# A change to a kernel

A Trainium2 kernel in raw Bass. Each change is traced through the code before it is run; then its result is given, and at the end why.

## The inputs

From the reference program:

~~~python
D_MODEL = 1024
BATCH = 1
SEQ = 512
DEPTH = 2
HEAD_DIM = 64
BLOCK = 128
DIFF_HEADS = 6
DIFF_QK_DIM = HEAD_DIM // 2
DIFF_V_DIM = HEAD_DIM
DIFF_WIDTH = DIFF_HEADS * DIFF_V_DIM
GMLP_GROUPS = 4
GMLP_GROUP_DIM = 64
GMLP_WIDTH = GMLP_GROUPS * GMLP_GROUP_DIM
CHUNK = 128
SWA_HEADS = 6
SWA_KV_HEADS = 2
SWA_GROUP = SWA_HEADS // SWA_KV_HEADS
SWA_WIDTH = SWA_HEADS * HEAD_DIM
WINDOW = 128
MIX_WIDTH = DIFF_WIDTH + GMLP_WIDTH + SWA_WIDTH
IN_SIZES = (DIFF_HEADS * 2 * DIFF_QK_DIM, DIFF_HEADS * 2 * DIFF_QK_DIM, DIFF_WIDTH,
            GMLP_WIDTH, GMLP_WIDTH,
            SWA_WIDTH, SWA_KV_HEADS * HEAD_DIM, SWA_KV_HEADS * HEAD_DIM)
IN_WIDTH = 384 + 384 + 384 + 256 + 256 + 384 + 128 + 128
D_FF = ((-(-8 * D_MODEL // 3) + 255) // 256) * 256
PLE_DIM = 256
N_ATTN_HEADS = DIFF_HEADS + SWA_HEADS
ALIBI_MAX_EXP = 8.0
EPS = 1e-6
NEG_INF = -1e30
RET_HEADS = 4
RET_DK = 128
RET_DV = 128
RET_CHUNK = 128
RET_THETA = 10000.0
DIL_HEADS = 8
DIL_DH = 64
def setup_inputs(seed=0):
    out = dict(first_inputs(seed))
    for name, value in second_inputs(seed + 1).items():
        if name != "x":
            out[name + "_2"] = value
    return out
def setup_inputs(seed=0):
    import zlib
    import numpy as np
    out = dict(_drawn_inputs(seed))
    spreads = {}
    factors = {'lam_q2': 6.723,
     'gmlp_ln_b': 4.587,
     'swa_sinks': 5.18,
     'g_ple_gate': 3.877,
     'ffn_pre_norm_2': 4.539,
     'gla_b_a_2': 5.654,
     'ffn_post_norm_2': 4.741}
    for name, (base, spread) in spreads.items():
        noise = np.random.default_rng([zlib.crc32(name.encode()), seed]).standard_normal(out[name].shape)
        drawn = base * np.exp(spread * noise) if base else spread * noise
        out[name] = __import__('jax').numpy.asarray(drawn.astype(out[name].dtype))
    for name, factor in factors.items():
        out[name] = (out[name] * factor).astype(out[name].dtype)
    return out
~~~

## The kernel

This version passes the check below. Parts that the changes do not touch are left out, as marked.

~~~python
import math
from contextlib import ExitStack
import numpy as np
import concourse.bass as bass
from concourse import mybir
F32 = mybir.dt.float32
F32R = mybir.dt.float32r
I32 = mybir.dt.int32
ACT = mybir.ActivationFunctionType
ALU = mybir.AluOpType
AX = mybir.AxisListType
P = 128
D = 1024
S = 512
KT = D // P
TB = S // P
# ... lines 17 to 20 left out
RING = 4
UNIT = 8 * P
DIFF_H, SWA_H, DIL_H, RET_H, GLA_H = 6, 6, 8, 4, 4
GLA_CHUNK = 64
GLA_DV = 256
AQ, AK, AV, BU, BV, CQ, CK, CV = 0, 3, 6, 9, 11, 13, 16, 17
# ... lines 27 to 32 left out
OUT, MISC = 5, 7
# ... lines 34 to 59 left out
        self.n, self.u0, self.e0, self.m0, self.moving = n, u0, e0, m0, moving
def plan():
    u, e, m, out = 0, len(LIN), 0, {}
    for name, n, banks, moving in linears():
# ... lines 64 to 67 left out
    at, n = {}, 0
# ... lines 69 to 75 left out
        at[name] = n
# ... lines 77 to 82 left out
def program(nc, x_in, p_in, weights, cols_in, gmlp_in, dist_in, ident_in, rotary_in,
            ret_dil_in, gla_in, wa2_in, y_out):
    lin, UNITS = plan()
    col_at, NCOL = column_layout()
    with ExitStack() as ctx:
        def sb(name, shape, dt=F32):
            return ctx.enter_context(nc.sbuf_tensor(name, shape, dt))
        def sem(name):
            return ctx.enter_context(nc.semaphore(name))
        x = sb("x", [P, KT, S])
        mvh = sb("mvh", [P, KT, S], F32R)
        mvl = sb("mvl", [P, KT, S], F32R)
        big = sb("big", [P, 28, S])
# ... lines 96 to 99 left out
        tab = sb("tab", [P, 2560])
        scr = sb("scr", [P, 10, S])
        cols = sb("cols", [P, NCOL])
        ident = sb("ident", [P, P])
# ... lines 104 to 107 left out
        g1, u1, s1 = scr[:, 0:2, :], scr[:, 2:4, :], scr[:, 4:6, :]
# ... lines 109 to 115 stand in the diff
            return scr[:, 3:10:3, :] if e else scr[:, 0:3, :]
        def diff_squares(t):
            return scr[:, 6, :] if t < 2 else big[:, 21, :]
        def window_cat(part, b):
            return part[:, 5:8, b * P:(b + 1) * P]
        diff_out = [big[:, 18 + t, :] for t in range(3)]
# ... lines 122 to 124 left out
        neg_max, row_sum = small[:, 48:64], small[:, 64:80]
        inv = small[:, 80:96]
        lam_s = small[:, 96:104]
# ... lines 128 to 130 left out
        osum, orstd, o_v, o_t = (small[:, 320 + 8 * i:328 + 8 * i] for i in range(4))
        norm_stats = diag[:, 0, 0:96]
        neg_sinks = small[:, 144:144 + SWA_H]
        sink_c = small[:, 160:168]
        decay = small[:, 168:200]
        var4, rstd4, neg_half = small[:, 128:132], small[:, 132:136], small[:, 136:137]
        diff_max, diff_sum = small[:, 256:264], small[:, 352:400]
        rec2, ratio = small[:, 300:304], small[:, 304:308]
        gvar = small[:, 308:312]
        ret_vars = small[:, 232:248]
        banks = [ctx.enter_context(nc.psum_tensor(f"bank{i}", [P, 512], F32)) for i in range(8)]
# ... lines 142 to 146 left out
        w_hi_ready, w_lo_ready, lo_by_dve = sem("w_hi_ready"), sem("w_lo_ready"), sem("lo_by_dve")
        unit_done, half_done = sem("unit_done"), sem("half_done")
        mv_free, mixed_free, mix_in_free = sem("mv_free"), sem("mixed_free"), sem("mix_in_free")
        out_done, last_out = sem("out_done"), sem("last_out")
        bank_free = sem("bank_free")
        mv_hi, mv_lo = sem("mv_hi"), sem("mv_lo")
# ... lines 153 to 163 left out
        vt_done, vt_copied = sem("vt_done"), sem("vt_copied")
        dil_scores, dil_scaled, dil_exp = sem("dil_scores"), sem("dil_scaled"), sem("dil_exp")
# ... lines 166 to 185 stand in the diff
        ret_var, ret_rstd, ret_shift = sem("ret_var"), sem("ret_rstd"), sem("ret_shift")
# ... lines 187 to 194 left out
        def ge(eng, s, v):
            if not isinstance(v, int) or v > 0:
                eng.wait_ge(s, v)
        def unit_loop(eng, n, body, tail=0):
# ... lines 199 to 215 left out
        def col(name, k=0, n=1):
            return cols[:, col_at[name] + k:col_at[name] + k + n]
# ... lines 218 to 229 left out
        class Group:
            def __init__(self, n):
# ... lines 232 to 239 left out
                self.banks = SCORE if self.diff else SCORE[0:2]
        DIFF_GROUPS = SWA_GROUPS = TB * 3
        GROUPS = [Group(n) for n in range(DIFF_GROUPS + SWA_GROUPS)]
# ... lines 243 to 250 stand in the diff
            last = 8 * (s - 8) - 1
            UNIT_SLOT[s] = max(n for n in range(SLOTS) if FIRST[n] <= last and sum(WORK[n]))
            UNIT_EARLY[s] = last < FIRST[UNIT_SLOT[s]] + WORK[UNIT_SLOT[s]][0]
        PLACE = {m: s for s, m in enumerate(A_TILES)}
        VT_SLOT = {3: 3, 4: 4, 13: 5}
# ... lines 256 to 271 stand in the diff
            return TB * l + b
        def pair(p):
            return GROUPS[p // 2], p % 2
# ... lines 275 to 283 left out
        def home_free(eng, l, p):
            g, e = pair(p)
            if g.diff and g.t:
# ... lines 287 to 294 stand in the diff
            if g.diff:
# ... lines 296 to 300 left out
        def sum_of(g, c):
            at = sum_at(g, c)
            return (diff_sum if g.diff else row_sum)[:, at:at + 1]
# ... lines 304 to 331 left out
        VT = {"a0": ([AV, AV + 1, AV + 2, BV, BV + 1, CV], 0), "a1": ([AV, AV + 1, AV + 2, BV, BV + 1, CV], 6),
# ... lines 333 to 342 left out
        DIRECT = {"final": KT - 1}
# ... lines 344 to 407 left out
        block = ctx.enter_context(nc.Block())
# ... lines 409 to 432 left out
        def _(pool):
# ... lines 434 to 458 left out
            chain = Chain(pool, pool_chain)
            def sub_norm(l, t):
# ... lines 461 to 488 stand in the diff
                    if UNIT_SLOT[s] == n:
                        splits(L.u0 + s + RING + 1)
                if n == 6:
# ... lines 492 to 508 stand in the diff
                i, m = s - 4, B_TILES[s]
                pool.wait_ge(bank_free, lin["b_mix_in0"].e0 + s + 1)
                nc.gpsimd.tensor_tensor(big[:, m, :], big[:, m, :], swapped[:, i % 2, :], ALU.add).then_inc(rotated, 1)
# ... lines 512 to 579 left out
            for l in range(LAYERS):
                a, out = lin[f"a_in{l}"], lin[f"a_out{l}"]
                if l == 0:
# ... lines 583 to 586 left out
                    splits(4)
# ... lines 588 to 594 stand in the diff
                    add_squares(f"a_out{l}", k, min(k + 1, SPLIT_FROM - 1))
# ... lines 596 to 633 left out
        def _(act):
# ... lines 635 to 713 left out
                def moved(k):
                    act.wait_ge(x_ready, XIN[name] + k + 1)
                    nc.scalar.activation(mvh[:, k, :], x[:, k, :], ACT.Copy, scale=col(f"b_post{l}", k)).then_inc(mv_hi, 1)
# ... lines 717 to 738 left out
            def ffn_out(name, in_name, tail=0):
# ... lines 740 to 748 left out
                if name[0] == "a":
                    l = int(name[-1])
                    act.wait_ge(p_loaded, 16 * (l + 1))
                    nc.scalar.activation(mvh[:, 4:6, :], y[:, 0:2, :], ACT.Copy).then_inc(p_hi, 1)
# ... lines 753 to 755 left out
                unit_loop(act, FT - 4, body)
# ... lines 757 to 769 stand in the diff
                def exps(p):
# ... lines 771 to 773 left out
                    nc.scalar.activation(e, e, ACT.Exp, scale=-1.0, bias=neg_max[:, at:at + 1],
                                         accum_out=row_sum[:, at:at + 1]).then_inc(dil_exp, 1)
                def copy_pt(p):
                    w = (dil_pair(p)[0] + 1) * P
                    act.wait_ge(dil_pt, p + 1)
                    if p >= 2:
                        act.wait_ge(dil_pv, p - 1)
                    nc.scalar.activation(ptile[:, p % 2, 0:w], banks[(0, 6)[p % 2]][:, 0:w],
                                         ACT.Copy).then_inc(dil_pt_copied, 1)
# ... lines 783 to 814 left out
            def ret_high(h):
                act.wait_ge(gated_ready, 2 * LAYERS + h + 1)
                nc.scalar.activation(mvh[:, h, :], ret_gated[:, h % 2, :], ACT.Copy).then_inc(mv_hi, 1)
            def attention_slot(l, n):
# ... lines 819 to 834 stand in the diff
                    home_free(act, l, p)
# ... lines 836 to 859 stand in the diff
                        exps(g, 0)
                        turned_value()
                        copy_pt(2 * n - 2)
# ... lines 863 to 890 stand in the diff
                        after_unit(L, 0, s)
            def transposed_value(key, i, bank=None):
                tiles, n0 = VT[key]
                act.wait_ge(vt_done, n0 + i + 1)
                nc.scalar.activation(big[:, tiles[i], :], (bank or banks[6 + i % 2])[:, :],
                                     ACT.Copy).then_inc(vt_copied, 1)
# ... lines 897 to 958 left out
            for l in range(LAYERS):
# ... lines 960 to 964 left out
                for s in range(9):
                    after_unit(L, 0, s)
                    if s == 5:
                        act.wait_ge(lam_sum, l + 1)
                        nc.scalar.activation(lam_s[:, 2:4], lam_s[:, 0:2], ACT.Exp).then_inc(lam_exp, 1)
                for i in range(3):
# ... lines 971 to 977 stand in the diff
# ... lines 978 to 980 left out
                    else:
                        act.wait_ge(unit_done, L.u0 + k + 1)
                    src = banks[BACK_A[i]][:, part(half)]
                    square(f"a_out{l}", i, src)
                    nc.scalar.activation(y[:, k, part(half)], src, ACT.Copy,
                                         scale=col(f"a_post{l}", k)).then_inc(y_scaled, 1)
# ... lines 987 to 1058 left out
        def _(dve):
# ... lines 1060 to 1185 left out
            def ffn_out(name, last_up):
# ... lines 1187 to 1201 left out
                with dve.Fori(0, (FT - 6) // RING) as t:
                    for j in range(RING):
# ... lines 1204 to 1210 stand in the diff
                src, i = banks[LIN[s % 4 if s < B_DENSE else s % 2]], s - 4
                dve.wait_ge(unit_done, L.u0 + s + 1)
                if not 0 <= i < 16:
                    nc.vector.tensor_tensor(big[:, m, :], src[:, :], rstd_b[:, :], ALU.mult).then_inc(bank_free, 1)
                    return
                cos, sin, step = (2, 3, 32) if i < 8 else (0, 1, 64)
# ... lines 1217 to 1302 left out
            def retention_tail():
# ... lines 1304 to 1306 left out
                ret_centre(3)
# ... lines 1308 to 1328 stand in the diff
                    if g.diff:
                        at = c
                        ge(dve, a_exp, ITEMS * l + g.item0 - 4 + c + 1 if g.n else 0)
                        bias, slope, first = diff_dist[:, 384 - g.qb * P:896 - g.qb * P], diff_slopes[h], 3e38
                    else:
                        p = 2 * g.n + c
                        at = p % 4
                        done = g.item0 + c - 3 if p >= DIFF_PAIRS + 4 else 4 * DIFF_GROUPS
# ... lines 1337 to 1356 stand in the diff
                            evacuate(l, s)
                if n == 0:
                    dve.wait_ge(tables, 16 * (2 * l + 2))
                if n < len(GROUPS):
                    g = GROUPS[n]
                    dve.wait_ge(a_scores, len(GROUPS) * l + n + 1)
                    for c in range(g.items):
# ... lines 1364 to 1370 stand in the diff
                    nc.vector.tensor_copy(diff_out[t], banks[OUT][:, :]).then_inc(o_taken, 1)
# ... lines 1372 to 1394 stand in the diff
                    dve.wait_ge(mv_hi, moved(l, f"d{m}") + 1)
                    nc.vector.scalar_tensor_tensor(out=mvl[:, m, :], in0=diff_out[m], scalar=col(f"g_sub{l}"),
                                                   in1=mvh[:, m, :].bitcast(F32), op0=ALU.mult,
                                                   op1=ALU.subtract).then_inc(mv_lo, 1)
# ... lines 1399 to 1411 left out
                if n in MIX:
# ... lines 1413 to 1432 stand in the diff
                prod = onorm[:, 0, 0:64].rearrange("p (a c) -> p a c", c=32)
                chain(nc.vector.tensor_tensor(prod, v[:, :, 0, :], v[:, :, 1, :], ALU.mult))
                nc.vector.reduce_sum(lam_s[:, 0:2], prod, AX.X).then_inc(lam_sum, 1)
# ... lines 1436 to 1463 left out
            def gmlp_low(l, g):
                dve.wait_ge(mv_hi, moved(l, f"g{g}") + 1)
                nc.vector.tensor_tensor(mvl[:, 3 + g, :], gtmp[:, g, :], mvh[:, 3 + g, :].bitcast(F32),
                                        ALU.subtract).then_inc(mv_lo, 1)
# ... lines 1468 to 1585 left out
            for l in range(LAYERS):
# ... lines 1587 to 1589 left out
                for s in range(9):
                    if s == 5:
                        lam(l)
# ... lines 1593 to 1599 stand in the diff
                mixed = post(f"a_mix{l}")
# ... lines 1601 to 1701 left out
        def _(pe):
# ... lines 1703 to 1943 left out
            def transpose_value(key, i, bank=None):
                tiles, n0 = VT[key]
                ge(pe, vt_copied, n0 + i - 1)
                for b in range(TB):
                    last = nc.tensor.transpose((bank or banks[6 + i % 2])[:, b * P:(b + 1) * P],
                                               big[:, tiles[i], b * P:(b + 1) * P], ident[:, :])
                last.then_inc(vt_done, 1)
# ... lines 1951 to 1985 left out
                def products(half):
                    if n >= len(B_WORK):
                        return
                    n0 = B_FIRST[n] + (B_WORK[n][0] if half else 0)
                    for i in range(n0, n0 + B_WORK[n][half]):
                        s, k = B_DENSE + i // 8, i % 8
                        if k == 0:
                            pe.wait_ge(w_lo_ready, L.u0 + s + 1)
                            pe.wait_ge(bank_free, L.e0 + s - 1)
                        last = three(banks[LIN[s % 2]], (L.u0 + s) % RING, k, k, k == 0, k == 7)
                        if k == 7:
                            last.then_inc(unit_done, 1)
# ... lines 1998 to 2091 left out
            def attention_slot(l, n):
# ... lines 2093 to 2108 left out
                    last.then_inc(a_scores, 1)
# ... lines 2110 to 2121 stand in the diff
                        else:
                            pt_ready(pe, l, p - 1 if p == DIFF_PAIRS else p - 2)
# ... lines 2124 to 2126 left out
                    last.then_inc(a_pt, 1)
                def products(half):
                    n0 = FIRST[n] + (WORK[n][0] if half else 0)
# ... lines 2130 to 2136 stand in the diff
                            pe.wait_ge(bank_free, L.e0 + s - 1)
# ... lines 2138 to 2143 stand in the diff
                    pe.wait_ge(bank_free, L.e0 + AV + 3)
                    transpose_value(f"a{l}", 2, banks[4])
# ... lines 2146 to 2153 stand in the diff
                        pe.wait_ge(a_scaled, ITEMS * l + 4 * DIFF_GROUPS)
# ... lines 2155 to 2172 stand in the diff
                    products(1)
                    if n in DIFF_SPREAD:
# ... lines 2175 to 2199 stand in the diff
                    for e in range(2):
                        last = nc.tensor.matmul(banks[OUT][64 * e:64 * e + 64, :], tok(AV + t, kb, 64 * e, 64),
                                                diff_probs(e)[:, kb, :], start=(kb == 0), stop=(kb == TB - 1))
                last.then_inc(a_pv, 1)
            def diff_turn(l, t):
                pe.wait_ge(osq_ready, 3 * l + t + 1)
                if t == 2:
                    pe.wait_ge(mix_taken, 2 * l + 2)
                for b in range(TB):
                    last = nc.tensor.transpose(diff_bank(t)[:, b * P:(b + 1) * P],
                                               diff_squares(t)[:, b * P:(b + 1) * P], ident[:, :])
                last.then_inc(osq_turned, 1)
            def diff_spread(l, t):
                pe.wait_ge(orstd_wide, 3 * l + t + 1)
                for b in range(TB):
                    last = nc.tensor.transpose(diff_bank(t)[:, b * P:(b + 1) * P],
                                               diff_squares(t)[:, b * P:(b + 1) * P], ident[:, :])
                last.then_inc(orstd_spread, 1)
            def weigh_window(l, qb):
                p = DIFF_PAIRS + 6 * qb + 4
                pt_ready(pe, l, p)
# ... lines 2221 to 2230 stand in the diff
                        last = nc.tensor.matmul(banks[OUT][64 * e:64 * e + 64, 0:3 * P], tok(CV, kb0 + i, 64 * e, 64),
# ... lines 2232 to 2269 stand in the diff
                        pe.wait_ge(w_lo_ready, out.u0 + i + 1)
# ... lines 2271 to 2478 left out
    at, n = column_layout()
# ... lines 2480 to 2508 left out
    diff = -np.abs(p - (np.arange(896)[None] - 384)).astype(np.float32)
# ... lines 2510 to 2558 left out
~~~

## The check

Each version is built for the chip and then run in the instruction-level simulator with its race detector on. The run must end, and the outputs must be finite and agree with the reference within bounds. A version can fail by a data race, a semaphore race, a deadlock, NaN or inf, wrong values, a read of memory that it has not written, or a refusal by the build. The simulator fills memory that was never written with NaN and refuses most reads of bytes that still belong to an earlier tile.

## Change 1, to the kernel above

~~~diff
--- before.py
+++ after.py
@@ -109,7 +109,6 @@
         sq = scr[:, 6:10, :]
         scaled, expo = y[:, 0:4, :], y[:, 4:8, :]
         comb, ptile, onorm = scr[:, 0:2, :], scr[:, 2:4, :], scr[:, 4:6, :]
-        window_rows, window_out = scr[:, 5, 0:3 * P], scr[:, 4, 0:3 * P]
         def diff_probs(e):
             return big[:, 20 + 4 * e:24 + 4 * e, :]
         def window_probs(e):
@@ -166,20 +165,20 @@
         dil_pt, dil_pt_copied, dil_pv = sem("dil_pt"), sem("dil_pt_copied"), sem("dil_pv")
         dil_normed, dil_turned = sem("dil_normed"), sem("dil_turned")
         a_scores, a_scaled, a_exp = sem("a_scores"), sem("a_scaled"), sem("a_exp")
-        rec_ready, ratio_ready, e2_ready, probs_ready = (sem("rec_ready"), sem("ratio_ready"), sem("e2_ready"),
-                                                         sem("probs_ready"))
+        rec_ready, ratio_ready, probs_even, probs_odd = (sem("rec_ready"), sem("ratio_ready"), sem("probs_even"),
+                                                         sem("probs_odd"))
         a_pt, a_pt_act, a_pt_dve, a_pv = sem("a_pt"), sem("a_pt_act"), sem("a_pt_dve"), sem("a_pv")
         o_taken, diff_normed = sem("o_taken"), sem("diff_normed")
         osq_turned, orstd_wide, orstd_spread = sem("osq_turned"), sem("orstd_wide"), sem("orstd_spread")
-        window_rec, window_spread, window_copied = sem("window_rec"), sem("window_spread"), sem("window_copied")
+        window_rec, window_weighed = sem("window_rec"), sem("window_weighed")
+        in_row = sem("in_row")
         gvar_ready, grstd_ready, gnorm_ready = sem("gvar_ready"), sem("grstd_ready"), sem("gnorm_ready")
         mix_taken = sem("mix_taken")
         osq_sums, osq_rstd = sem("osq_sums"), sem("osq_rstd")
         pool_chain = sem("pool_chain")
-        osq_ready, onorm_ready = sem("osq_ready"), sem("onorm_ready")
+        osq_ready = sem("osq_ready")
         gated_ready, mixer_gates = sem("gated_ready"), sem("mixer_gates")
         lam_sum, lam_exp = sem("lam_sum"), sem("lam_exp")
-        sink_sum, sink_exp = sem("sink_sum"), sem("sink_exp")
         vn_ready, mixed_done = sem("vn_ready"), sem("mixed_done")
         rstd_spread, tables_scaled, rotated = sem("rstd_spread"), sem("tables_scaled"), sem("rotated")
         ret_scores, ret_decayed, ret_pv = sem("ret_scores"), sem("ret_decayed"), sem("ret_pv")
@@ -243,8 +242,8 @@
         PAIRS, DIFF_PAIRS = 2 * len(GROUPS), 2 * DIFF_GROUPS
         ITEMS = GROUPS[-1].item0 + GROUPS[-1].items
         SLOTS = len(GROUPS) + 1
-        WORK = ([(3, 3)] * 5 + [(0, 0)] + [(3, 3)] * 3 + [(0, 0)] + [(3, 3)] * 3 + [(1, 1)] * 3 + [(0, 0)] * 4
-                + [(1, 1)] * 5)
+        WORK = ([(3, 3)] * 5 + [(1, 2)] + [(3, 3)] * 3 + [(1, 2), (3, 2), (3, 2), (2, 2), (0, 0), (1, 1), (1, 1), (0, 0)]
+                + [(1, 1), (1, 0), (0, 1), (1, 1), (1, 0), (0, 1), (1, 0), (1, 0)])
         FIRST = [sum(a + b for a, b in WORK[:n]) for n in range(len(WORK) + 1)]
         UNIT_SLOT, UNIT_EARLY = {}, {}
         for s in range(9, 18):
@@ -256,16 +255,16 @@
         DIFF_PV = {5: 0, 9: 1, 13: 2}
         DIFF_SQUARE = {6: 0, 10: 1, 14: 2}
         DIFF_TURN = {6: 0, 10: 1, 15: 2}
-        DIFF_SUM = {7: 0, 11: 1, 15: 2}
-        DIFF_SPREAD = {8: 0, 12: 1, 16: 2}
-        DIFF_OUT = {16: 0, 17: 1, 18: 2}
+        DIFF_SUM = {6: 0, 10: 1, 15: 2}
+        DIFF_SPREAD = {8: 0, 12: 1, 17: 2}
+        DIFF_OUT = {14: 0, 15: 1, 19: 2}
         SWA_PV = {16: 0, 19: 1, 22: 2}
-        SWA_ON = {16: 0, 19: 1, 22: 2, 24: 3}
-        SWA_SPREAD = {17: 0, 20: 1, 23: 2}
-        SWA_OUT = {19: 0, 22: 1, 24: 2}
+        SWA_OUT = {17: 0, 20: 1, 23: 2}
         MIX = {13: 0, 14: 1}
-        GATE = {15: 0, 17: 1}
-        A_ORDER = ["d0", "g0", "d1", "d2", "g1", "w0", "w1", "w2", "w3"]
+        GATE = {15: 0, 16: 1}
+        GATE_OUT = {17: 0, 18: 1}
+        OUT_TILES = ((0, "d0"), (1, "d1"), (3, "g0"), (4, "g1"), (2, "d2"))
+        A_ORDER = ["d0", "d1", "w0", "g0", "g1", "d2", "w1", "w2", "w3"]
         def moved(l, what):
             return lin[f"a_out{l}"].m0 + A_ORDER.index(what)
         def w_block(l, b):
@@ -287,8 +286,15 @@
                 eng.wait_ge(a_pv, 7 * l + g.t)
             if not g.diff and g.qb:
                 eng.wait_ge(a_pv, 7 * l + 3 + g.qb)
+        def pt_by_act(p):
+            return p < DIFF_PAIRS or p % 2 == 0
         def pt_ready(eng, l, p):
-            eng.wait_ge(a_pt_dve if p % 2 else a_pt_act, len(GROUPS) * l + p // 2 + 1)
+            if p < DIFF_PAIRS:
+                eng.wait_ge(a_pt_act, 36 * l + p + 1)
+            elif p % 2 == 0:
+                eng.wait_ge(a_pt_act, 36 * l + DIFF_PAIRS + (p - DIFF_PAIRS) // 2 + 1)
+            else:
+                eng.wait_ge(a_pt_dve, 12 * l + (p - DIFF_PAIRS) // 2 + 1)
         def diff_bank(t):
             return banks[OUT if t < 2 else MISC]
         def max_of(g, c):
@@ -461,28 +467,33 @@
                 n = 3 * l + t
                 l1 = diff_sum[:, 16 * t:16 * t + 16:2]
                 pool.wait_ge(osq_sums, n + 1)
-                ge(pool, orstd_wide, n)
                 chain(nc.gpsimd.tensor_tensor(o_t, l1, l1, ALU.mult))
                 chain(nc.gpsimd.tensor_scalar(o_t, o_t, EPS, None, ALU.mult))
                 chain(nc.gpsimd.tensor_scalar(o_v, osum, 1.0 / 64, None, ALU.mult))
                 chain(nc.gpsimd.tensor_tensor(o_v, o_v, o_t, ALU.add))
-                nc.gpsimd.tensor_tensor(orstd, o_v, neg_half.broadcast_to([P, 8]), ALU.pow).then_inc(osq_rstd, 1)
+                chain(nc.gpsimd.tensor_tensor(orstd, o_v, neg_half.broadcast_to([P, 8]), ALU.pow))
+                nc.gpsimd.tensor_copy(diff_squares(t).rearrange("p (g d) -> p g d", d=64),
+                                      orstd.unsqueeze(2).broadcast_to([P, 8, 64])).then_inc(orstd_wide, 1)
             def attention_slot(l, n):
                 L = lin[f"a_in{l}"]
+                if n == 12:
+                    gmlp_rows(l, 1)
                 if n < DIFF_GROUPS:
                     g = GROUPS[n]
-                    for e in range(2):
-                        r = DIFF_PAIRS * l + 2 * n + e
-                        at = 2 * (n % 2) + e
-                        pool.wait_ge(rec_ready, r + 1)
-                        nc.gpsimd.tensor_scalar(ratio[:, at:at + 1], sum_of(g, 2 * e), rec2[:, at:at + 1],
-                                                lam_s[:, 4:5], ALU.mult, ALU.mult).then_inc(ratio_ready, 1)
+                    at = 2 * (n % 2) + 1
+                    pool.wait_ge(rec_ready, DIFF_GROUPS * l + n + 1)
+                    chain(nc.gpsimd.tensor_scalar(ratio[:, at:at + 1], sum_of(g, 2), rec2[:, at:at + 1],
+                                                  lam_s[:, 4:5], ALU.mult, ALU.mult))
+                    chain(nc.gpsimd.tensor_scalar(expo[:, 3, :], expo[:, 3, :], ratio[:, at:at + 1], None, ALU.mult))
+                    ge(pool, a_pt, PAIRS * l + 2 * n if n else 0)
+                    nc.gpsimd.tensor_tensor(comb[:, 1, :], expo[:, 2, :], expo[:, 3, :], ALU.add).then_inc(probs_odd, 1)
+                elif n < len(GROUPS):
+                    g = GROUPS[n]
                     for e in range(2):
                         p = 2 * n + e
-                        pool.wait_ge(e2_ready, DIFF_PAIRS * l + p + 1)
-                        ge(pool, a_pt, PAIRS * l + p - 1 if p >= 2 else 0)
-                        nc.gpsimd.tensor_tensor(comb[:, e, :], expo[:, 2 * e, :], expo[:, 2 * e + 1, :],
-                                                ALU.add).then_inc(probs_ready, 1)
+                        pool.wait_ge(window_rec, 24 * l + p - DIFF_PAIRS + 1)
+                        nc.gpsimd.tensor_scalar(expo[:, p % 4, 0:g.w], expo[:, p % 4, 0:g.w], rec2[:, p % 4:p % 4 + 1],
+                                                None, ALU.mult).then_inc(window_weighed, 1)
                 if n in DIFF_SUM:
                     sub_norm(l, DIFF_SUM[n])
                 for s in UNIT_SLOT:
@@ -492,17 +503,19 @@
                     pool.wait_ge(gvar_ready, l + 1)
                     nc.gpsimd.tensor_tensor(sm_y[:, 8:8 + TB], gvar, neg_half.broadcast_to([P, TB]),
                                             ALU.pow).then_inc(grstd_ready, 1)
-                if n in (9, 10):
-                    pool.wait_ge(gnorm_ready, TB * (l + 1))
-                    row, op = (tab[:, 0:256], ALU.mult) if n == 9 else (tab[:, 256:512], ALU.add)
-                    for m in range(2):
-                        vn = big[:, BV + m, :].rearrange("p (b c) -> p b c", c=P)
-                        last = nc.gpsimd.tensor_tensor(vn, vn, row[:, m * P:(m + 1) * P].unsqueeze(1).broadcast_to(
-                            [P, TB, P]), op)
-                        if n == 10 and m:
-                            last.then_inc(vn_ready, 1)
-                        else:
-                            chain(last)
+                if n == 9:
+                    gmlp_rows(l, 0)
+            def gmlp_rows(l, step):
+                pool.wait_ge(gnorm_ready, TB * (l + 1))
+                row, op = (tab[:, 256:512], ALU.add) if step else (tab[:, 0:256], ALU.mult)
+                for m in range(2):
+                    vn = big[:, BV + m, :].rearrange("p (b c) -> p b c", c=P)
+                    last = nc.gpsimd.tensor_tensor(vn, vn, row[:, m * P:(m + 1) * P].unsqueeze(1).broadcast_to(
+                        [P, TB, P]), op)
+                    if step and m:
+                        last.then_inc(vn_ready, 1)
+                    else:
+                        chain(last)
             def scale_table(i):
                 nc.gpsimd.tensor_tensor(y[:, i, :], y[:, i, :], rstd_b[:, :], ALU.mult).then_inc(tables_scaled, 1)
             def rotate(s):
@@ -588,7 +601,7 @@
                     add_squares("a_in0", 4, KT)
                     root("a_in0")
                 splits(a.u0 + 9 + RING)
-                for n in range(max(UNIT_SLOT.values()) + 1):
+                for n in range(len(GROUPS)):
                     attention_slot(l, n)
                 for k in range(SPLIT_FROM):
                     splits(out.u0 + RING + k + 1)
@@ -757,13 +770,11 @@
                 for f in range(FT - 4, FT - max(tail, 1)):
                     after_unit(L, 0, f)
             def window_high(l, b):
-                act.wait_ge(onorm_ready, w_block(l, b) + 1)
-                nc.scalar.activation(window_cat(mvh, b), window_out.rearrange("p (a b) -> p a b", b=P),
+                act.wait_ge(a_pv, 7 * l + 3 + b + 1)
+                if b == 0:
+                    act.wait_ge(unit_done, lin[f"a_in{l}"].u0 + 18)
+                nc.scalar.activation(window_cat(mvh, b), banks[OUT][:, 0:3 * P].rearrange("p (a b) -> p a b", b=P),
                                      ACT.Copy).then_inc(mv_hi, 1)
-            def window_copy(l, b):
-                act.wait_ge(window_spread, w_block(l, b) + 1)
-                ge(act, onorm_ready, w_block(l, b))
-                nc.scalar.activation(window_rows, banks[MISC][:, 0:3 * P], ACT.Copy).then_inc(window_copied, 1)
             def mixer_slot(n):
                 L = lin["b_mix_in0"]
                 r = n - DIL_GROUPS
@@ -819,16 +830,16 @@
                 def exps(g, c):
                     act.wait_ge(a_scaled, ITEMS * l + g.item0 + c + 1)
                     if g.diff:
-                        at = c
-                        ge(act, probs_ready, DIFF_PAIRS * l + 2 * g.n - 1 + c // 2)
+                        at, w = c, g.w
+                        ge(act, probs_odd if c // 2 else probs_even, DIFF_GROUPS * l + g.n)
                     else:
                         p = 2 * g.n + c
-                        at = p % 4
+                        at, w = p % 4, g.w + 1
                         if p < DIFF_PAIRS + 4:
-                            act.wait_ge(probs_ready, DIFF_PAIRS * (l + 1))
+                            act.wait_ge(probs_odd if at // 2 else probs_even, DIFF_GROUPS * (l + 1))
                         else:
                             act.wait_ge(a_pt, PAIRS * l + p - 3)
-                    nc.scalar.activation(expo[:, at, 0:g.w], scaled[:, at, 0:g.w], ACT.Exp, scale=-1.0,
+                    nc.scalar.activation(expo[:, at, 0:w], scaled[:, at, 0:w], ACT.Exp, scale=-1.0,
                                          bias=max_of(g, c), accum_out=sum_of(g, c)).then_inc(a_exp, 1)
                 def copy_pt(p):
                     act.wait_ge(a_pt, PAIRS * l + p + 1)
@@ -836,24 +847,21 @@
                     nc.scalar.activation(pt_home(p), pt_source(p), ACT.Copy).then_inc(a_pt_act, 1)
                 def turned_value():
                     if n in VT_SLOT:
-                        transposed_value(f"a{l}", VT_SLOT[n], banks[4])
-                def weigh(p):
-                    at = p % 4
-                    act.wait_ge(ratio_ready, DIFF_PAIRS * l + p + 1)
-                    e2 = expo[:, 2 * (p % 2) + 1, :]
-                    nc.scalar.activation(e2, e2, ACT.Copy, scale=ratio[:, at:at + 1]).then_inc(e2_ready, 1)
+                        transposed_value(f"a{l}", VT_SLOT[n], banks[OUT if n < DIFF_GROUPS else 4])
                 L = lin[f"a_in{l}"]
+                if n in DIFF_SQUARE:
+                    t = DIFF_SQUARE[n]
+                    act.wait_ge(o_taken, 3 * l + t + 1)
+                    nc.scalar.activation(diff_squares(t), diff_out[t], ACT.Square).then_inc(osq_ready, 1)
                 if n < DIFF_GROUPS:
                     g = GROUPS[n]
                     exps(g, 0)
                     exps(g, 1)
                     exps(g, 2)
-                    turned_value()
                     if n:
                         copy_pt(2 * n - 2)
                     exps(g, 3)
-                    weigh(2 * n)
-                    weigh(2 * n + 1)
+                    turned_value()
                 else:
                     if n < len(GROUPS):
                         g = GROUPS[n]
@@ -863,28 +871,20 @@
                         exps(g, 1)
                     else:
                         copy_pt(2 * n - 2)
-                    if n > DIFF_GROUPS and GROUPS[n - 1].t == 2:
-                        act.wait_ge(sink_sum, l * TB + GROUPS[n - 1].qb + 1)
-                        nc.scalar.activation(sink_c[:, 0:SWA_H], sink_c[:, 0:SWA_H], ACT.Exp).then_inc(sink_exp, 1)
-                if n in DIFF_SQUARE:
-                    t = DIFF_SQUARE[n]
-                    act.wait_ge(o_taken, 3 * l + t + 1)
-                    nc.scalar.activation(diff_squares(t), diff_out[t], ACT.Square).then_inc(osq_ready, 1)
+                if n and pt_by_act(2 * n - 1):
+                    copy_pt(2 * n - 1)
                 if n in DIFF_OUT:
                     m = DIFF_OUT[n]
                     act.wait_ge(diff_normed, 3 * l + m + 1)
-                    if m == 0:
-                        act.wait_ge(unit_done, L.u0 + 18)
+                    act.wait_ge(in_row, 7 * l + m + 1)
                     nc.scalar.activation(mvh[:, m, :], diff_out[m], ACT.Copy,
                                          scale=col(f"g_sub{l}")).then_inc(mv_hi, 1)
-                if n in SWA_SPREAD:
-                    window_copy(l, SWA_SPREAD[n])
                 if n in SWA_OUT:
-                    b = SWA_OUT[n]
-                    window_high(l, b)
-                if n - 1 in GATE:
-                    g = GATE[n - 1]
+                    window_high(l, SWA_OUT[n])
+                if n in GATE_OUT:
+                    g = GATE_OUT[n]
                     act.wait_ge(gated_ready, 2 * l + g + 1)
+                    act.wait_ge(in_row, 7 * l + 3 + g + 1)
                     nc.scalar.activation(mvh[:, 3 + g, :], gtmp[:, g, :], ACT.Copy).then_inc(mv_hi, 1)
                 for s in UNIT_SLOT:
                     if UNIT_SLOT[s] == n:
@@ -971,7 +971,6 @@
                     transposed_value(f"a{l}", i, banks[4 + i % 2])
                 for n in range(SLOTS):
                     attention_slot(l, n)
-                window_copy(l, TB - 1)
                 window_high(l, TB - 1)
                 L = lin[f"a_out{l}"]
                 def out_taken(i):
@@ -1204,7 +1203,7 @@
                         body(t, 6 + j)
             def window_low(l, b):
                 dve.wait_ge(mv_hi, moved(l, f"w{b}") + 1)
-                nc.vector.tensor_tensor(window_cat(mvl, b), window_out.rearrange("p (a b) -> p a b", b=P),
+                nc.vector.tensor_tensor(window_cat(mvl, b), banks[OUT][:, 0:3 * P].rearrange("p (a b) -> p a b", b=P),
                                         window_cat(mvh, b).bitcast(F32), ALU.subtract).then_inc(mv_lo, 1)
             def mixer_unit(s):
                 L, m = lin["b_mix_in0"], B_TILES[s]
@@ -1308,21 +1307,6 @@
                 for h in (2, 3):
                     ret_gate(h)
                     ret_low(h)
-            def window_sums(l, b):
-                block = w_block(l, b)
-                H = SWA_H
-                dve.wait_ge(sink_exp, l * TB + b + 1)
-                ge(dve, window_spread, block)
-                ls = row_sum[:, 8 * (b % 2):8 * (b % 2) + H]
-                chain(nc.vector.tensor_tensor(sink_c[:, 0:H], sink_c[:, 0:H], ls, ALU.add))
-                nc.vector.reciprocal(window_rows.rearrange("p (t e d) -> p t e d", e=2, d=64),
-                                     sink_c[:, 0:H].rearrange("p (e t) -> p t e", e=2).unsqueeze(3).broadcast_to(
-                                         [P, 3, 2, 64])).then_inc(window_rec, 1)
-            def window_normalised(l, b):
-                dve.wait_ge(a_pv, 7 * l + 3 + b + 1)
-                dve.wait_ge(window_copied, w_block(l, b) + 1)
-                nc.vector.tensor_tensor(window_out, banks[OUT][:, 0:3 * P], window_rows,
-                                        ALU.mult).then_inc(onorm_ready, 1)
             def attention_slot(l, n):
                 def scale_scores(g, c):
                     h = g.heads[c // 2 if g.diff else c]
@@ -1337,20 +1321,37 @@
                         dve.wait_ge(a_exp, ITEMS * l + done)
                         c0 = (g.kb0 - g.qb + 1) * P
                         bias, slope, first = swa_dist[:, c0:c0 + g.w], swa_slopes[h], neg_sinks[:, h:h + 1]
+                        nc.vector.tensor_copy(scaled[:, at, g.w:g.w + 1], first)
                     nc.vector.tensor_tensor_reduce(out=scaled[:, at, 0:g.w], in0=banks[g.banks[c]][:, 0:g.w], in1=bias,
                                                    scale=-float(slope), scalar=first, op0=ALU.add, op1=ALU.min,
                                                    accum_out=max_of(g, c)).then_inc(a_scaled, 1)
-                def reciprocal_sum(p):
-                    g, e = pair(p)
-                    at = p % 4
-                    dve.wait_ge(a_exp, ITEMS * l + g.item0 + 2 * e + 2)
-                    if p >= 4:
-                        dve.wait_ge(ratio_ready, DIFF_PAIRS * l + p - 3)
-                    nc.vector.reciprocal(rec2[:, at:at + 1], sum_of(g, 2 * e + 1)).then_inc(rec_ready, 1)
+                def weigh_even():
+                    at = 2 * (n % 2)
+                    dve.wait_ge(a_exp, ITEMS * l + g.item0 + 2)
+                    chain(nc.vector.reciprocal(rec2[:, at:at + 1], sum_of(g, 1)))
+                    chain(nc.vector.tensor_scalar(ratio[:, at:at + 1], sum_of(g, 0), rec2[:, at:at + 1], lam_s[:, 4:5],
+                                                  ALU.mult, ALU.mult))
+                    ge(dve, a_pt, PAIRS * l + 2 * n - 1 if n else 0)
+                    nc.vector.scalar_tensor_tensor(out=comb[:, 0, :], in0=expo[:, 1, :], scalar=ratio[:, at:at + 1],
+                                                   in1=expo[:, 0, :], op0=ALU.mult, op1=ALU.add).then_inc(probs_even, 1)
+                def reciprocal_odd():
+                    at = 2 * (n % 2) + 1
+                    dve.wait_ge(a_exp, ITEMS * l + g.item0 + 4)
+                    if n >= 2:
+                        dve.wait_ge(probs_odd, DIFF_GROUPS * l + n - 1)
+                    nc.vector.reciprocal(rec2[:, at:at + 1], sum_of(g, 3)).then_inc(rec_ready, 1)
+                def window_reciprocal(c):
+                    at = (2 * n + c) % 4
+                    dve.wait_ge(a_exp, ITEMS * l + g.item0 + c + 1)
+                    nc.vector.reciprocal(rec2[:, at:at + 1], sum_of(g, c)).then_inc(window_rec, 1)
                 def copy_pt(p):
                     dve.wait_ge(a_pt, PAIRS * l + p + 1)
                     home_free(dve, l, p)
                     nc.vector.tensor_copy(pt_home(p), pt_source(p)).then_inc(a_pt_dve, 1)
+                def normalise(t):
+                    dve.wait_ge(orstd_spread, 3 * l + t + 1)
+                    dve.wait_ge(o_taken, 3 * l + t + 1)
+                    nc.vector.tensor_tensor(diff_out[t], diff_bank(t)[:, :], diff_out[t], ALU.mult).then_inc(diff_normed, 1)
                 def units(early):
                     for s in UNIT_SLOT:
                         if UNIT_SLOT[s] == n and UNIT_EARLY[s] == early:
@@ -1364,7 +1365,9 @@
                         scale_scores(g, c)
                 units(True)
                 if n < DIFF_GROUPS:
-                    reciprocal_sum(2 * n)
+                    weigh_even()
+                elif n < len(GROUPS):
+                    window_reciprocal(0)
                 if n in DIFF_PV:
                     t = DIFF_PV[n]
                     dve.wait_ge(a_pv, 7 * l + t + 1)
@@ -1372,23 +1375,11 @@
                 if n in DIFF_SUM:
                     t = DIFF_SUM[n]
                     dve.wait_ge(osq_turned, 3 * l + t + 1)
-                    ge(dve, osq_rstd, 3 * l + t)
+                    ge(dve, orstd_wide, 3 * l + t)
                     nc.vector.reduce_sum(osum, diff_bank(t)[:, :].rearrange("p (g d) -> p g d", d=64),
                                          AX.X).then_inc(osq_sums, 1)
-                if n in SWA_ON:
-                    window_sums(l, SWA_ON[n])
-                if n in DIFF_SPREAD:
-                    t = DIFF_SPREAD[n]
-                    dve.wait_ge(osq_rstd, 3 * l + t + 1)
-                    nc.vector.tensor_copy(diff_squares(t).rearrange("p (g d) -> p g d", d=64),
-                                          orstd.unsqueeze(2).broadcast_to([P, 8, 64])).then_inc(orstd_wide, 1)
-                if n in SWA_SPREAD:
-                    window_normalised(l, SWA_SPREAD[n])
-                if n in DIFF_SPREAD:
-                    t = DIFF_SPREAD[n]
-                    dve.wait_ge(orstd_spread, 3 * l + t + 1)
-                    dve.wait_ge(o_taken, 3 * l + t + 1)
-                    nc.vector.tensor_tensor(diff_out[t], diff_bank(t)[:, :], diff_out[t], ALU.mult).then_inc(diff_normed, 1)
+                if n in DIFF_SPREAD and n >= DIFF_GROUPS:
+                    normalise(DIFF_SPREAD[n])
                 if n in DIFF_OUT:
                     m = DIFF_OUT[n]
                     dve.wait_ge(diff_normed, 3 * l + m + 1)
@@ -1413,20 +1404,17 @@
                     gmlp_mixed(l, MIX[n])
                 if n in GATE:
                     gmlp_gate(l, GATE[n])
-                if n - 1 in GATE:
-                    gmlp_low(l, GATE[n - 1])
+                if n in GATE_OUT:
+                    gmlp_low(l, GATE_OUT[n])
                 if n < DIFF_GROUPS:
-                    reciprocal_sum(2 * n + 1)
-                if n:
+                    reciprocal_odd()
+                elif not pt_by_act(2 * n - 1):
                     copy_pt(2 * n - 1)
+                if n in DIFF_SPREAD and n < DIFF_GROUPS:
+                    normalise(DIFF_SPREAD[n])
+                if DIFF_GROUPS <= n < len(GROUPS):
+                    window_reciprocal(1)
                 units(False)
-                if n < len(GROUPS) and not g.diff and g.t == 2:
-                    dve.wait_ge(a_scaled, ITEMS * l + g.item0 + 2)
-                    at = 8 * (g.qb % 2)
-                    if g.qb:
-                        dve.wait_ge(window_rec, w_block(l, g.qb))
-                    nc.vector.tensor_tensor(sink_c[:, 0:SWA_H], neg_max[:, at:at + SWA_H],
-                                            col(f"sinks{l}", 0, SWA_H), ALU.add).then_inc(sink_sum, 1)
             def lam(l):
                 init = 0.8 - 0.6 * math.exp(-0.3 * l)
                 v = col(f"lam{l}", 0, 128).rearrange("p (a b c) -> p a b c", b=2, c=32)
@@ -1593,7 +1581,6 @@
                     evacuate(l, s)
                 for n in range(SLOTS):
                     attention_slot(l, n)
-                window_normalised(l, TB - 1)
                 window_low(l, TB - 1)
                 variance(f"a_out{l}", 0)
                 dve.wait_ge(y_scaled, 11 * l + 8)
@@ -2110,12 +2097,12 @@
                 def transpose_probs(p):
                     g, e = pair(p)
                     if g.diff:
-                        pe.wait_ge(probs_ready, DIFF_PAIRS * l + p + 1)
+                        pe.wait_ge(probs_odd if e else probs_even, DIFF_GROUPS * l + g.n + 1)
                         src = comb[:, e, :]
                         if p:
                             pt_ready(pe, l, p - 1)
                     else:
-                        pe.wait_ge(a_exp, ITEMS * l + g.item0 + e + 1)
+                        pe.wait_ge(window_weighed, 24 * l + p - DIFF_PAIRS + 1)
                         src = expo[:, p % 4, :]
                         if p == DIFF_PAIRS + 1:
                             pe.wait_ge(a_scaled, ITEMS * l + 4 * DIFF_GROUPS)
@@ -2130,7 +2117,7 @@
                     for i in range(n0, n0 + WORK[n][half]):
                         s, k = 9 + i // 8, i % 8
                         if s > 17:
-                            partial(l, (i - 72) // 5, (i - 72) % 5, (i - 72) % 5 + 1)
+                            partial(l, i % 2, [OUT_TILES[(i - 72) // 2]])
                             continue
                         if k == 0:
                             pe.wait_ge(w_lo_ready, L.u0 + s + 1)
@@ -2138,6 +2125,8 @@
                         last = three(banks[LIN[s % 2]], (L.u0 + s) % RING, k, k, k == 0, k == 7)
                         if k == 7:
                             last.then_inc(unit_done, 1)
+                        elif s == 17:
+                            last.then_inc(in_row, 1)
                 if n < len(GROUPS):
                     scores(n)
                 if n == 0:
@@ -2146,8 +2135,11 @@
                 if n in VT_SLOT:
                     i = VT_SLOT[n]
                     pe.wait_ge(bank_free, L.e0 + PLACE[VT[f"a{l}"][0][i]] + 1)
-                    pt_ready(pe, l, 2 * n - 3)
-                    transpose_value(f"a{l}", i, banks[4])
+                    if n < DIFF_GROUPS:
+                        pe.wait_ge(vt_copied, 6 * l + i)
+                    else:
+                        pt_ready(pe, l, 2 * n - 3)
+                    transpose_value(f"a{l}", i, banks[OUT if n < DIFF_GROUPS else 4])
                 if n in MIX:
                     g = MIX[n]
                     if g == 0:
@@ -2155,18 +2147,14 @@
                     else:
                         pe.wait_ge(mix_taken, 2 * l + 1)
                     gmlp(l, g)
-                if n in SWA_PV:
-                    weigh_window(l, SWA_PV[n])
-                if n in SWA_SPREAD:
-                    window_rows_of(l, SWA_SPREAD[n])
                 even, odd = 2 * n - 2, 2 * n - 1
                 if n <= DIFF_GROUPS:
                     products(0)
                     if n in DIFF_PV:
                         weigh_diff(l, DIFF_PV[n])
+                    if n in DIFF_TURN:
+                        diff_turn(l, DIFF_TURN[n])
                     if n:
-                        if n in VT_SLOT:
-                            pe.wait_ge(vt_copied, 6 * l + VT_SLOT[n] + 1)
                         if n == 1:
                             pe.wait_ge(vt_copied, 6 * l + 3)
                         transpose_probs(even)
@@ -2175,25 +2163,27 @@
                         diff_spread(l, DIFF_SPREAD[n])
                     if n:
                         transpose_probs(odd)
-                    if n in DIFF_TURN:
-                        diff_turn(l, DIFF_TURN[n])
                     return
                 if n in DIFF_PV:
                     weigh_diff(l, DIFF_PV[n])
                 if n in DIFF_TURN:
                     diff_turn(l, DIFF_TURN[n])
+                if n in DIFF_SPREAD:
+                    diff_spread(l, DIFF_SPREAD[n])
+                products(0)
+                if n in SWA_PV:
+                    weigh_window(l, SWA_PV[n])
                 for p in (even, odd):
-                    if p == DIFF_PAIRS and n in VT_SLOT:
-                        pe.wait_ge(vt_copied, 6 * l + VT_SLOT[n] + 1)
+                    if p == DIFF_PAIRS:
+                        pe.wait_ge(vt_copied, 6 * l + 6)
                     transpose_probs(p)
-                    products(p % 2)
-                    if n in DIFF_SPREAD and p == even:
-                        diff_spread(l, DIFF_SPREAD[n])
+                    if p == even:
+                        products(1)
             def weigh_diff(l, t):
                 pt_ready(pe, l, 8 * t + 6)
                 pt_ready(pe, l, 8 * t + 7)
                 if t == 0:
-                    pe.wait_ge(vt_copied, 6 * l + 3)
+                    pe.wait_ge(vt_copied, 6 * l + 5)
                 else:
                     pe.wait_ge(diff_normed, 3 * l + t)
                 for kb in range(TB):
@@ -2221,10 +2211,9 @@
                 pt_ready(pe, l, p + 1)
                 if qb == 0:
                     pe.wait_ge(vt_copied, 6 * l + 6)
-                    pe.wait_ge(diff_normed, 3 * l + 2)
                     pe.wait_ge(o_taken, 3 * (l + 1))
                 else:
-                    pe.wait_ge(onorm_ready, w_block(l, qb))
+                    pe.wait_ge(mv_lo, moved(l, f"w{qb - 1}") + 1)
                 kb0, kb1 = max(0, qb - 1), min(TB, qb + 2)
                 for i in range(kb1 - kb0):
                     for e in range(2):
@@ -2232,38 +2221,27 @@
                                                 window_probs(e)[:, i, 0:3 * P], start=(i == 0),
                                                 stop=(i == kb1 - kb0 - 1))
                 last.then_inc(a_pv, 1)
-            def window_rows_of(l, qb):
-                pe.wait_ge(window_rec, w_block(l, qb) + 1)
-                if qb == 0:
-                    pe.wait_ge(diff_normed, 3 * (l + 1))
-                else:
-                    pe.wait_ge(window_copied, w_block(l, qb))
-                for t in range(3):
-                    last = nc.tensor.transpose(banks[MISC][:, t * P:(t + 1) * P],
-                                               window_rows[:, t * P:(t + 1) * P], ident[:, :])
-                last.then_inc(window_spread, 1)
-            def partial(l, i, k0, k1):
+            def partial(l, i, tiles):
                 out = lin[f"a_out{l}"]
-                if k0 == 0:
-                    pe.wait_ge(w_lo_ready, out.u0 + i + 1)
-                    if i < 2:
-                        pe.wait_ge(bank_free, lin[f"a_in{l}"].e0 + 17 + i)
-                for k in range(k0, k1):
-                    if i == 0 and k < 5:
-                        pe.wait_ge(mv_lo, moved(l, ("d0", "d1", "d2", "g0", "g1")[k]) + 1)
+                for k, moving in tiles:
+                    if k == 0:
+                        pe.wait_ge(w_lo_ready, out.u0 + i + 1)
+                        if i < 2:
+                            pe.wait_ge(bank_free, lin[f"a_in{l}"].e0 + 17 + i)
+                    pe.wait_ge(mv_lo, moved(l, moving) + 1)
                     last = three(banks[BACK_A[i]], (out.u0 + i) % RING, k, k, k == 0, k == KT - 1)
-                if k1 == KT:
+                if k == KT - 1:
                     last.then_inc(unit_done, 1)
             def attention_tail(l):
+                last_tiles = [(5, "w3"), (6, "w3"), (7, "w3")]
                 pe.wait_ge(a_scaled, ITEMS * (l + 1))
-                window_rows_of(l, TB - 1)
-                partial(l, 2, 0, 5)
+                partial(l, 2, OUT_TILES[0:2])
                 weigh_window(l, TB - 1)
-                partial(l, 3, 0, 5)
-                pe.wait_ge(mv_lo, moved(l, "w3") + 1)
+                partial(l, 2, OUT_TILES[2:])
+                partial(l, 3, OUT_TILES)
                 for i in range(RING):
-                    partial(l, i, 5, KT)
-                partial(l, RING, 0, KT)
+                    partial(l, i, last_tiles)
+                partial(l, RING, [*OUT_TILES, *last_tiles])
                 out = lin[f"a_out{l}"]
                 def product(i, k, half):
                     if k == 0 and half == 0:
~~~

### Trace

1. Hunks in order.
 - `window_rows`, `window_out` (scr 4, 5) go.
 - Semaphores: `probs_even/odd`, `window_weighed`, `in_row` arrive; `e2_ready`, `probs_ready`, `sink_*`, `window_spread`, `window_copied`, `onorm_ready` go.
 - `WORK`, slot tables, `OUT_TILES`, `A_ORDER` change.
 - `pt_ready` gets new counts.
 - Pool: broadcasts `orstd`, weighs odd diff pairs and window rows in place, splits `gmlp_rows`, runs 24 slots.
 - ACT: `window_high` reads bank 5; window `exps` take one more column; odd diff `copy_pt`; `turned_value` from bank 5; `in_row` waits.
 - DVE: sink column, `weigh_even`, reciprocals, `normalise`.
 - PE: new waits, order and `partial`.

2. `WORK` has 5+1+3+8+8 = 25 entries, equal to SLOTS. FIRST is 0, 6, 12, 18, 24, 30, 33, 39, 45, 51, 54, 59, 64, 68, 68, 70, 72, 72, 74, 75, 76, 78, 79, 80, 81, 82. That is 72 unit products and 10 partials (5 tiles by 2 banks). `UNIT_SLOT` for 9..17 becomes 1, 2, 3, 5, 7, 8, 10, 11, 15. Does any unit start before its bank is evacuated in an earlier slot? Unit 14 starts at i=40 in slot 7 and needs unit 12, evacuated late in slot 5. Unit 16 starts at i=56 in slot 10 and needs unit 14, evacuated in slot 8. Unit 17 starts at i=64 in slot 12 and needs unit 15, slot 10. All are behind, so no cycle.

3. Pool splits follow `UNIT_SLOT`: unit 17's weights come at s=13 (slot 7), out units 0 to 3 at s=14..17 (slots 8, 10, 11, 15). The partials of slots 17 to 24 use 0 and 1, the tail 2 and 3. Ready in time.

4. `in_row`: `elif s == 17` gives k=0..6, seven per layer. d0 waits 7l+1 (k=0), d1 7l+2, g0 7l+4 (k=3), g1 7l+5 (i=68, slot 14), d2 7l+3. `mvh[:, m]` is thus overwritten only after the last unit's product with that tile; `mvl` follows through `mv_hi`. w0 needs tile 7, whose product increments `unit_done`; `window_high` with b=0 waits for u0+18. Every overwritten tile has its own wait.

5. Does `A_ORDER` match emission? ACT emits d0 (14), d1 (15), w0 then g0 (17), g1 (18), d2 (19), w1 (20), w2 (23), w3 in the tail. ACT agrees. DVE's `window_low` call is in left-out lines, before `MIX`, hence before g0 in slot 17. The list agrees.

6. Diff even pair. `weigh_even` waits for a_exp item0+2, chains reciprocal and ratio, waits a_pt 2n-1 (pair 2n-2 turned, so `comb[:,0]` is free), and increments `probs_even`. ACT rewrites expo 0 and 1 only after `probs_even` 12l+n. `lam_s[:, 4:5]` is read on DVE for the first time; its writer stands in left-out lines, and no printed line contradicts an order.

7. Odd pair. Pool waits `rec_ready` 12l+n+1, chains the ratio and the in-place scale of expo 3, waits a_pt 2n, adds into `comb[:,1]`. `reciprocal_odd` rewrites rec2 slots 1 and 3 after `probs_odd` n-1, which covers Pool's use in n-2. PE turns pair 2n-1 on `probs_odd`, and pair 2n-2 on `probs_even`. For n=3, pairs 4 and 5 need weights of n=2. Acyclic.

8. PT counts. ACT copies pairs 0..23 in order (2n-2, 2n-1 for n=1..12), then 24, 26, ..46: 36 per layer. DVE copies 25..47: 12. At n=12 DVE's `elif not pt_by_act(23)` is false and ACT copies it. `36 * l + p + 1` and `12 * l + ...` fit.

9. Values transposed into bank 5 at slots 3 and 4. The removed vt wait before `transpose_probs` concerned bank 4. New waits `vt_copied` 6l+3 and 6l+4 order the bank after each prior copy, and `weigh_diff(0)` waits 6l+5 before writing bank 5. The copy by ACT in slot 4 precedes PE slot 5's need. No bank conflict.

10. Norm of the diff heads. Turn 0 in PE slot 6 waits `osq_ready`, which follows `o_taken` from DVE slot 5, so bank 5 is read first. DVE sums, Pool chains and writes `diff_squares(t)` after `osq_sums`, which implies the turning read it. PE spreads in slot 8, DVE normalises, and `weigh_diff(1)` waits `diff_normed` 3l+1. `osum` is rewritten after `orstd_wide` 3l+t. For t=2, bank 7 and slots 14, 15, 15, 17. The removed `ge(pool, orstd_wide, n)` was for a reader now on Pool itself. Held.

11. Window sink. DVE writes `scaled[:, at, g.w:g.w+1]` with -sink; exp with scale -1 and bias -max gives exp(sink - max), and accum_out sums it with the row. That is the removed `sink_c` sum. Width is at most 384+1 of 512. The copy carries no increment: can ACT read it early? `a_scaled` comes from the next DVE instruction, and the Trainium skill (PSUM page) calls the VectorE queue strict FIFO; on the VectorE page the next op normally starts after the pipe empties. By the end of the long reduce the column has landed. The earlier exp of the slot is covered by the `a_exp` wait in front.

12. Window weighing. `window_reciprocal` writes rec2[p%4] after exp p, which for p≥28 waited a_pt p-3, so pair p-4 was weighed and turned. For p=25 does Pool's n=10 read of rec2[1] come first? ACT at n=11 waited `probs_odd` 12l+11 in exps 2, which includes n=10, and exp 25 follows on ACT. For p=26 and 27 `probs_odd` 12(l+1) is waited directly. Pool multiplies expo in place, PE waits `window_weighed`. Counts are 24 per layer.

13. Bank 5 for windows. `weigh_window(0)` waits `o_taken` 3(l+1), and t=2's later work uses bank 7, so the removed `diff_normed` wait is not needed there. ACT copies from PSUM; DVE's subtract has one PSUM input and waits `mv_hi`. `weigh_window(qb)` waits `mv_lo` of w(qb-1): slots 17<19, 20<22, 23<tail. ACT and DVE reads are serialised.

14. Partials. i=72,73 are d0 into both banks, 80,81 d2. k=0 comes first (start) and k=7 last (stop), each once per bank. Bank waits e0+17 and e0+18 stand at k=0. The tail does units 2, 3, then k=5..7 for four units, then unit 4: `unit_done` stays in order. `mv_lo` d0 is from slot 14, g0 17, g1 18, d2 19, all before use.

15. GMLP rows: multiply at Pool slot 9, chained; add at the top of 12, `vn_ready` before slot 13's mix. The order is kept.

16. Weighing: no step leaves an open fault. The riskiest new access is the unsignalled sink column, closed by `.then_inc(a_scaled, 1)` on the following DVE instruction; the reshuffled bank 5 comes next, closed by the `vt_copied` and `mv_lo` waits. Left-out lines (`lam`, `BACK_A`) keep some doubt. The forecast is a pass.

Verdict before the run: it passes the check (chance of passing: 85 in 100).

### Result

The version passed the check. It also gave the right result on a Trainium2 chip.

## Why change 1 passed

A near version deadlocked:

~~~text
DeadlockException: Deadlock detected!
simulate(): machine quiescent with 9 timeline(s) still parked — deadlock:
  Core 0: ACT waits for PE, PE waits for PL, PL waits for ACT.
  The program has branches, so an instruction said to be still to come may never run.
  Core 0: ACT is stuck at I-1895 (EventSemaphore, just before kernel.py:847): a_pt (Sem168) is 32 and must be >= 33. PE I-9192 (Matmult, kernel.py:2112) would add 1, but comes 3 instructions after I-9189, where PE is stuck; 63 more instructions would add to it.
[cut]
~~~

From that version to this one:

~~~diff
--- before.py
+++ after.py
@@ -602,5 +602,5 @@
                     root("a_in0")
                 splits(a.u0 + 9 + RING)
-                for n in range(max(UNIT_SLOT.values()) + 1):
+                for n in range(len(GROUPS)):
                     attention_slot(l, n)
                 for k in range(SPLIT_FROM):
~~~

The place that could most easily break is the Pool engine's new duty in the window groups. PE no longer turns a window pair after `a_exp`; it waits `window_weighed` for `24 * l + p - DIFF_PAIRS + 1`, which only Pool increments, twice in each slot n = 12 to 23. `range(len(GROUPS))` runs Pool over slots 0 to 23, so all 24 increments per layer are issued.

The near version kept `range(max(UNIT_SLOT.values()) + 1)`. `UNIT_SLOT` peaks at 15, so Pool ran slots 0 to 15 and weighed pairs 24 to 31: 8 increments. Pair 32 needs `window_weighed` 9. The message agrees: `a_pt` is 32, that is pairs 0 to 31 turned, and ACT needs 33, the value of its `copy_pt(32)`. PE is stuck just before that pair's transposes and, by the message, waits for Pool; `window_weighed` is the only count of Pool's among the printed waits there, though the printed part of the message does not name that semaphore. Pool, past its slots, waits for ACT, and the cycle closes.

The old bound was harmless in the kernel before the change: there Pool's slots held nothing for the window groups' transposes, whose printed waits were `a_exp`, `a_scaled`, `pt_ready` and, before the first pair, `vt_copied`, none of them a count of Pool's. The rule, from the code: an engine's slot loop must reach every slot whose increments another engine awaits.

The trace in hindsight. Step 12 decided it, with "Counts are 24 per layer"; but it never set that count against the loop bound that supplies it, which step 1 only listed as "runs 24 slots". Recounted: `len(GROUPS)` is 24, Pool weighs 12 groups of 2 pairs, so 24 holds.

Step 5 rested on the left-out place of the `window_low` call and step 6 on the writer of `lam_s[:, 4:5]`; the run found no fault in either. Step 11's "the column has landed" is an inference: the VectorE page calls the pipe drain no data-visibility fence. The right result on the chip supports it for that run without proving the order.

To carry over. When a change gives an engine new per-slot increments that another engine waits for, compare that engine's slot-loop bound with the last slot that needs them, above all where the bound was derived from other work such as `UNIT_SLOT`.
